# A change to a kernel

A Trainium2 kernel in raw Bass. Each change is traced through the code before it is run; then its result is given, and at the end why.

## The inputs

From the reference program:

~~~python
D_MODEL = 1024
BATCH = 1
SEQ = 256
DEPTH = 1
DEC_BATCH = 8
DEC_SEQ = 8
PAST_LEN = 2048
PAGE_SIZE = 128
D_CONV = D_MODEL // 2
CONV_WIDTH = 31
DN_HEADS = 4
DN_HEAD_DIM = 128
DN_WIDTH = DN_HEADS * DN_HEAD_DIM
SHORT_WIDTH = 4
DELTA_CHUNK = 64
N_EXPERTS = 32
TOP_K = 4
D_FF = D_MODEL
SWIGLU_LIMIT = 7.0
SWIGLU_ALPHA = 1.702
MOE_BLOCK = 128
EPS = 1e-6
D_IN = 2 * D_CONV + 4 * DN_WIDTH + 2 * DN_HEADS + 2 * D_MODEL
kernel_name = "hybrid_conformer_conv_gated_deltanet_moe_step"
_drawn_inputs = setup_inputs
def setup_inputs(seed: int = 0) -> dict:
    key = jax.random.key(seed)
    ks = jax.random.split(key, 32)
    f32 = jnp.float32
    def nrm(k, shape, scale):
        return jax.random.normal(k, shape, f32) * scale
    dt = jnp.exp(jax.random.uniform(ks[12], (DEPTH, DN_HEADS), f32)
                 * (np.log(0.1) - np.log(0.001)) + np.log(0.001))
    dt_bias = dt + jnp.log(-jnp.expm1(-dt))
    return {
        'x_prompt': nrm(ks[0], (BATCH, SEQ, D_MODEL), 1.0),
        'x_sample': nrm(ks[1], (DEC_BATCH, DEC_SEQ, D_MODEL), 1.0),
        'state_conv': nrm(ks[2], (DEPTH, DEC_BATCH, CONV_WIDTH - 1, D_CONV), 0.5),
        'state_short_conv': nrm(ks[3], (DEPTH, DEC_BATCH, SHORT_WIDTH - 1, 3 * DN_WIDTH), 1.0),
        'state_delta': nrm(ks[4], (DEPTH, DEC_BATCH, DN_HEADS, DN_HEAD_DIM, DN_HEAD_DIM), 0.05),
        'norm1_g': 1.0 + nrm(ks[5], (DEPTH, D_MODEL), 0.02),
        'w_in': nrm(ks[6], (DEPTH, D_MODEL, D_IN), D_MODEL ** -0.5),
        'conv_dw_w': nrm(ks[7], (DEPTH, CONV_WIDTH, D_CONV), CONV_WIDTH ** -0.5),
        'conv_dw_b': nrm(ks[8], (DEPTH, D_CONV), 0.02),
        'conv_ln_g': 1.0 + nrm(ks[9], (DEPTH, D_CONV), 0.02),
        'conv_ln_b': nrm(ks[10], (DEPTH, D_CONV), 0.02),
        'w_conv_out': nrm(ks[11], (DEPTH, D_CONV, D_MODEL), D_CONV ** -0.5),
        'short_conv_w': nrm(ks[13], (DEPTH, SHORT_WIDTH, 3 * DN_WIDTH), SHORT_WIDTH ** -0.5),
        'a_log': jnp.log(jax.random.uniform(ks[14], (DEPTH, DN_HEADS), f32, 1.0, 16.0)),
        'dt_bias': dt_bias,
        'delta_norm_g': 1.0 + nrm(ks[15], (DEPTH, DN_HEAD_DIM), 0.02),
        'w_delta_out': nrm(ks[16], (DEPTH, DN_WIDTH, D_MODEL), DN_WIDTH ** -0.5),
        'w_merge_out': nrm(ks[17], (DEPTH, D_MODEL, D_MODEL), D_MODEL ** -0.5),
        'norm2_g': 1.0 + nrm(ks[18], (DEPTH, D_MODEL), 0.02),
        'router_w': nrm(ks[19], (DEPTH, D_MODEL, N_EXPERTS), D_MODEL ** -0.5),
        'router_b': nrm(ks[20], (DEPTH, N_EXPERTS), 0.01),
        'w_gate_up': nrm(ks[21], (DEPTH, N_EXPERTS, D_MODEL, 2 * D_FF), D_MODEL ** -0.5),
        'b_gate_up': nrm(ks[22], (DEPTH, N_EXPERTS, 2 * D_FF), 0.01),
        'w_down': nrm(ks[23], (DEPTH, N_EXPERTS, D_FF, D_MODEL), D_FF ** -0.5),
        'b_down': nrm(ks[24], (DEPTH, N_EXPERTS, D_MODEL), 0.01),
        'final_norm_g': 1.0 + nrm(ks[25], (D_MODEL,), 0.02),
    }
def setup_inputs(seed=0):
    import zlib
    import numpy as np
    out = dict(_drawn_inputs(seed))
    spreads = {}
    factors = {'b_gate_up': 8.0, 'b_down': 8.0, 'final_norm_g': 2.796}
    for name, (base, spread) in spreads.items():
        noise = np.random.default_rng([zlib.crc32(name.encode()), seed]).standard_normal(out[name].shape)
        drawn = base * np.exp(spread * noise) if base else spread * noise
        out[name] = __import__('jax').numpy.asarray(drawn.astype(out[name].dtype))
    for name, factor in factors.items():
        out[name] = (out[name] * factor).astype(out[name].dtype)
    return out
~~~

## The kernel

This version passes the check below. Parts that the changes do not touch are left out, as marked.

~~~python
from contextlib import ExitStack
import numpy as np
import concourse.bass as bass
from concourse import mybir
ALU = mybir.AluOpType
ACT = mybir.ActivationFunctionType
F32 = mybir.dt.float32
I32 = mybir.dt.int32
U32 = mybir.dt.uint32
P = 128
D = 1024
KD = D // P
NP, NSEQ, TS = 256, 8, 8
NS = NSEQ * TS
N = NP + NS
TILES = [(0, 128), (128, 128), (256, 64)]
NT = len(TILES)
# ... lines 18 to 20 left out
H = 4
E = 32
SLOTS = 64
LATE = 32
LATER = (N - SLOTS) // LATE
EPS = 1e-6
# ... lines 27 to 32 stand in the diff
CEXT, SEXT = CPW + NSEQ * CSW, SPW + NSEQ * SSW
LEVELS = 7
SAMPLE_LEVELS = 3
Q_SCALE = P ** -0.5
BIAS_BANKS = [(6, 7), (4, 5)]
# ... lines 38 to 71 left out
class Steps:
    def __init__(self, sem, base=0):
        self.sem, self.base, self.n = sem, base, 0
    def done(self, instruction):
        instruction.then_inc(self.sem, 1)
        self.n += 1
    def wait(self, engine):
        engine.wait_ge(self.sem, self.base + self.n)
def hybrid_step(nc, xT, x_prompt, x_sample, w_main, w_ab, params, consts, conv_state, short_state,
# ... lines 81 to 83 left out
    with ExitStack() as ctx:
        made = {}
        def sem(name):
            if name not in made:
                made[name] = ctx.enter_context(nc.semaphore(name))
            return made[name]
        SIZE = 53200
        arena = ctx.enter_context(nc.sbuf_tensor("arena", [P, SIZE], F32))
        ps = ctx.enter_context(nc.psum_tensor("ps", [P, 8, 512], F32))
        def region(at, *shape):
            n = int(np.prod(shape))
            assert at + n <= SIZE, (at, shape)
            v = arena[:, at:at + n]
            if len(shape) == 1:
                return v
            names = "abcd"[:len(shape)]
            return v.rearrange(f"p ({' '.join(names)}) -> p {' '.join(names)}",
                               **{m: s for m, s in zip(names[1:], shape[1:])})
# ... lines 102 to 109 left out
        xs = take(NT, D)
        con_at = at[0]
        ident = take(P)
# ... lines 113 to 115 left out
        stat, stat_y, stat_t = take(NT), take(NT), take(NT)
# ... lines 117 to 130 left out
        gates = take(NT, E + 1)
# ... lines 132 to 136 left out
        def rows(t):
            return slice(0, P) if t < 2 else slice(P - NS, P)
# ... lines 139 to 143 left out
        hT = region(6656, KD, N)
# ... lines 145 to 169 left out
        s_decay = early(H, NSEQ)
        sm = early(NT, 8)
        ekl = early(NT, H)
# ... lines 173 to 211 stand in the diff
        def prm(name):
            o, w = PAR[name]
            return par[:, o:o + w]
        ones, cid = cst("ones"), cst("ident")
        levels = cst("levels").rearrange("p (l n) -> p l n", l=LEVELS)
        qT, kT, vT = qkv[:, 0:H], qkv[:, H:2 * H], qkv[:, 2 * H:3 * H]
# ... lines 218 to 223 left out
        def heads(b, rows, n):
            return ps[0:rows, b, :].rearrange("p (h n) -> p h n", h=H)[:, :, 0:n]
        def over(a, rows, *shape):
            return a.to_broadcast([rows, *shape])
        def tok(t):
            return slice(TILES[t][0], TILES[t][0] + TILES[t][1])
        block = ctx.enter_context(nc.Block())
        @block.sync
        def _(sp):
            sp.dma_start(x_fm, xT).then_inc(sem("ld_xT"), 16)
# ... lines 234 to 260 stand in the diff
                    sp.dma_start(gu[p][:, 2 * r:2 * r + 2], w_gate_up[bass.ds(e, 1), 2 * r * P:2 * (r + 1) * P, :]
                                 .rearrange("o (k p) n -> p (o k) n", p=P)).then_inc(sem(f"ld_gu{p}_{r}"), 16)
# ... lines 263 to 267 left out
            sp.wait_ge(sem("s_s_done"), H)
            sp.dma_start(bg, b_gate_up).then_inc(sem("ld_bg"), 16)
            for name, value in FRONT_STORES:
                sp.wait_ge(sem(name), value)
            load_gu(0, 0)
# ... lines 273 to 278 stand in the diff
            def released(e):
                sp.wait_ge(sem("y_mm"), e + 1)
                later = sp.value_load(flags[0:1, bass.ds(e * LATER, 1)], min_val=0, max_val=1)
                with sp.If(later):
                    with sp.Fori(0, LATER) as b:
                        f = sp.value_load(flags[0:1, bass.ds(e * LATER + b, 1)], min_val=0, max_val=1)
                        with sp.If(f):
                            sp.reg_add(blocks, blocks, 1)
                    sp.wait_ge(sem("late_y_mm"), sp.snap(blocks))
                    sp.sem_inc(sem("late_released"), 1)
            with sp.Fori(0, E // 2 - 1) as i:
                for p in range(2):
                    released(2 * i + p)
                    load_dn(2 * i + (p + 1))
# ... lines 293 to 300 stand in the diff
            pool.memset(cext[:, :, 0:CW - 1], 0.0).then_inc(sem("zeros"), 1)
# ... lines 302 to 306 left out
            pool.dma_start(xs[:, 0:2], x_prompt.rearrange("(t p) n -> p t n", p=P)).then_inc(sem("ld_x"), 16)
            pool.dma_start(xs[0:NS, 2], x_sample).then_inc(sem("ld_x"), 16)
            pool.dma_start(wco, w_conv_out.rearrange("(k p) n -> p k n", p=P)).then_inc(sem("ld_wco"), 16)
            pool.wait_ge(sem("glu"), 2 * CC)
            pool.wait_ge(sem("ld_hist"), 16 * (CC + NSEQ))
# ... lines 312 to 314 left out
            pool.wait_ge(sem("u_evac"), Z0)
# ... lines 316 to 329 stand in the diff
        def _(act):
            def root(y, v, count):
                act.wait_ge(sem("root_in"), count)
                act.activation(y, v, ACT.Sqrt).then_inc(sem("root_out"), 1)
            act.dma_start(par, params).then_inc(sem("ld_par"), 16)
            act.dma_start(con, consts).then_inc(sem("ld_con"), 16)
            act.dma_start(ident, consts[:, CON["ident"][0]:CON["ident"][0] + P]).then_inc(sem("ld_con"), 16)
# ... lines 337 to 340 left out
            root(rb_y, rb, 1)
# ... lines 342 to 348 stand in the diff
                    act.activation(csq[:, c - VAL0], src, ACT.Copy).then_inc(sem("u_evac"), 1)
                elif c < Z0:
                    act.activation(qext[:, c - Q0, SW - 1:SPW], src[:, 0:NP], ACT.Copy)
                    act.activation(qext_s[:, c - Q0, :, SW - 1:], seqs(src), ACT.Copy).then_inc(sem("u_evac"), 1)
                elif c < GA0:
                    act.activation(zs[:, c - Z0], src, ACT.Silu).then_inc(sem("u_evac"), 1)
                elif c < GB0:
                    act.activation(sgA[:, c - GA0], src, ACT.Sigmoid).then_inc(sem("u_evac"), 1)
                else:
                    act.activation(sgB[:, c - GB0], src, ACT.Sigmoid).then_inc(sem("u_evac"), 1)
            for c in range(MEAN_AT + 1):
                evacuate(c)
            act.wait_ge(sem("c_centred"), 1)
            act.activation(csq, cacc, ACT.Square).then_inc(sem("c_squared"), 1)
# ... lines 363 to 374 stand in the diff
            act.activation(x_fm, qkv[:, 0:2 * H], ACT.Square).then_inc(sem("qkv_act"), 1)
            act.wait_ge(sem("ld_par"), 16)
            act.activation(prm("a_log"), prm("a_log"), ACT.Exp).then_inc(sem("decay_act"), 1)
            root(head_y, head_ss, 3)
            act.wait_ge(sem("sp_in"), 1)
            act.activation(t2, t2, ACT.Exp, scale=-1.0).then_inc(sem("decay_act"), 1)
# ... lines 381 to 388 stand in the diff
                if t == 0:
                    act.wait_ge(sem("co_done"), 1)
                act.activation(eg[:, :, tok(t)], heads(0, P, n), ACT.Exp).then_inc(sem("eg_ready"), 1)
                act.wait_ge(sem("d_pre"), t + 1)
                act.activation(dT[0:n, :, tok(t)], dT[0:n, :, tok(t)], ACT.Exp).then_inc(sem("d_exp"), 1)
                act.wait_ge(sem("ekl_pre"), t + 1)
                act.activation(ekl[0:n, t], ekl[0:n, t], ACT.Exp).then_inc(sem("ekl_ready"), 1)
                act.wait_ge(sem("at_mm"), t + 1)
                act.activation(vb[0:n, t], heads(6, n, P), ACT.Copy).then_inc(sem("vb_ready"), 1)
            for t in range(NT):
                n = TILES[t][1]
                act.wait_ge(sem(f"inv_umm{t}"), 1)
                act.activation(tI[0:n, t, :, 0:n], heads(2 * t, n, n), ACT.Copy).then_inc(sem(f"inv_u{t}"), 1)
            for l in range(1, LEVELS):
                for t in range(NT):
                    if t == 2 and l >= SAMPLE_LEVELS:
                        continue
                    n = TILES[t][1]
                    act.wait_ge(sem(f"inv_umm{t}"), l + 1)
# ... lines 408 to 413 stand in the diff
            act.activation(oT[:, :, P:2 * P], heads(7, P, P), ACT.Copy).then_inc(sem("o_copied"), 1)
            act.wait_ge(sem("x_mm"), 1)
            act.wait_ge(sem("w2_read"), 1)
            xv = ps[:, 2, :].rearrange("p (h s a t) -> p h s a t", h=H, s=NSEQ, a=2)
# ... lines 418 to 421 left out
            act.activation(osq, oT, ACT.Square).then_inc(sem("o_squared"), 1)
            root(head_y, head_ss, 4)
            def square_x(t):
                n = TILES[t][1]
                act.wait_ge(sem("x2_done"), 2 * t + 2)
                if t:
                    act.wait_ge(sem("x2_ss"), t)
                act.activation(junk[0:n], xs[0:n, t], ACT.Square,
                               accum_out=stat[0:n, t:t + 1]).then_inc(sem("x2_ss"), 1)
                root(stat_y[0:n, t:t + 1], stat[0:n, t:t + 1], 5 + t)
            def exp_top(t):
                r = rows(t)
                act.wait_ge(sem("top_ready"), t + 1)
                act.activation(top[r, t, 0:4], top[r, t, 0:4], ACT.Exp,
                               bias=rsm[r, t:t + 1], accum_out=rsm[r, 4 + t:5 + t]).then_inc(sem("top_exp"), 1)
# ... lines 437 to 439 left out
            square_x(2)
# ... lines 441 to 449 stand in the diff
            act.activation(xt, ps[:, 3, :], ACT.Copy).then_inc(sem("xt_ready"), 1)
            act.wait_ge(sem("routed"), 1)
            with act.Fori(0, E // 2) as i:
                for p in range(2):
# ... lines 454 to 458 left out
                    act.activation(xt, ps[:, 3, :], ACT.Copy).then_inc(sem("xt_ready"), 1)
                    act.wait_ge(sem("t_mm"), e + 1)
                    act.activation(actT, heads(0, P, P), ACT.Copy).then_inc(sem("gt_ready"), 1)
                    if p:
                        act.activation(gT, ps[:, 1, 0:N], ACT.Copy).then_inc(sem("gt_ready"), 1)
                    act.wait_ge(sem("y_mm"), e + 1)
                    act.activation(ysb[SLOTS * p:SLOTS * (p + 1), 0], ps[0:SLOTS, 2, :], ACT.Copy)
                    act.activation(ysb[SLOTS * p:SLOTS * (p + 1), 1], ps[SLOTS:P, 2, :],
                                   ACT.Copy).then_inc(sem("y_ready"), 1)
                    later = act.value_load(flags[0:1, bass.ds(e * LATER, 1)], min_val=0, max_val=1)
                    with act.If(later):
                        with act.Fori(0, LATER) as b:
                            f = act.value_load(flags[0:1, bass.ds(e * LATER + b, 1)], min_val=0, max_val=1)
                            with act.If(f):
                                m = act.snap(blocks)
                                act.wait_ge(sem("late_x_gathered"), m + 1)
                                act.activation(xt[0:2 * LATE], ps[0:2 * LATE, 3, :],
                                               ACT.Copy).then_inc(sem("late_xt_ready"), 1)
# ... lines 477 to 480 left out
                                act.activation(actT[:, :, 0:2 * LATE], heads(1, P, 2 * LATE), ACT.Copy)
                                act.activation(late_g, ps[0:2 * LATE, 4, 0:N], ACT.Copy).then_inc(sem("late_gt_ready"), 1)
# ... lines 483 to 494 stand in the diff
                for t in range(NT):
                    for h in range(count):
                        c = 2 * H * t + h
                        i = pe.matmul(ps[0:TILES[t][1], bank, c:c + 1], squares[:, h, tok(t)], ones[:, 0:1],
# ... lines 499 to 512 left out
            def project(j, first=False):
                for k in range(KD):
                    if first:
                        pe.wait_ge(sem("h_ready"), k + 1)
                    i = pe.matmul(ps[:, j, 0:N], wring[:, j, k], hT[:, k], start=(k == 0), stop=(k == KD - 1))
                i.then_inc(sem("u_mm"), 1)
            def project_ring(c):
                for j in range(RING):
                    pe.wait_ge(sem(f"ld_w{j}"), 16 * (c // RING) + 16)
                    pe.wait_ge(sem("u_evac"), c + (j - RING + 1))
                    project(j)
            for j in range(RING):
                pe.wait_ge(sem(f"ld_w{j}"), 16)
                project(j, first=(j == 0))
            with pe.Fori(1, MEAN_AT // RING) as i:
                for j in range(RING):
                    pe.wait_ge(sem(f"ld_w{j}"), 16 * i + 16)
                    pe.wait_ge(sem("u_evac"), RING * i + (j - RING + 1))
# ... lines 531 to 544 left out
            for m in range(KD):
                if m < 4:
                    pe.wait_ge(sem("u_evac"), MEAN_AT + RING + m + 1)
                else:
                    pe.wait_ge(sem("co_evac"), m - 3)
# ... lines 550 to 556 left out
            for t in range(NT):
                n = TILES[t][1]
                for k in range(KD):
# ... lines 560 to 571 stand in the diff
            pe.wait_ge(sem("qk_norm"), 2)
            pe.wait_ge(sem("g_ready"), 1)
            pe.wait_ge(sem("decay_act"), 4)
            pe.wait_ge(sem("co_evac"), KD)
            for t in range(NT):
                n = TILES[t][1]
# ... lines 578 to 605 stand in the diff
                    n = TILES[t][1]
# ... lines 607 to 614 left out
                for t in range(NT):
# ... lines 616 to 619 left out
                    for h in range(H):
                        i = pe.matmul(heads(2 * t + 1, n, n)[:, h], u_sb[0:n, t, h, 0:n], tT[0:n, t, h, 0:n],
                                      start=True, stop=True)
                    for h in range(H):
# ... lines 624 to 629 stand in the diff
                i = pe.matmul(heads(6, P, P)[:, h], tT[:, 0, h], vb[:, 0, h], start=True, stop=True)
# ... lines 631 to 678 left out
            head_squares(H, osq, 0, sem("on_mm"))
            pe.wait_ge(sem("head_root"), 2)
            spread_heads(0, H, sem("on_mm"))
            pe.wait_ge(sem("og_ready"), 1)
            pe.wait_ge(sem("ld_wdo"), 16)
# ... lines 684 to 689 left out
                i.then_inc(sem("do_mm"), 1)
# ... lines 691 to 704 left out
                    pe.wait_ge(sem("s_s_done"), h)
# ... lines 706 to 722 left out
            pe.wait_ge(sem("ld_wm"), 32)
# ... lines 724 to 733 left out
            pe.wait_ge(sem("x2_done"), 2)
# ... lines 735 to 738 left out
            pe.wait_ge(sem("x2_done"), 4)
            route(1)
            turn_h2(2)
# ... lines 742 to 774 stand in the diff
                    for c in range(2):
                        m = pe.matmul(ps[slots * c:slots * (c + 1), 3, :], pk[rows(t), t, 0:slots],
# ... lines 777 to 814 left out
            pe.wait_ge(sem("ld_bg"), 16)
# ... lines 816 to 822 stand in the diff
                    e = 2 * i + p
# ... lines 824 to 828 left out
                    if p == 0:
                        pe.wait_ge(sem("y_ready"), e + 1)
                        combine(0, *pair, sem("c_mm"))
                        combine(1, *pair, sem("c_mm"))
# ... lines 833 to 841 left out
                    if p == 0:
                        pe.wait_ge(sem("added"), 6 * i + 2)
                        combine(2, *pair, sem("c_mm"))
# ... lines 845 to 869 left out
            pe.wait_ge(sem("y_ready"), E + 1)
            combine(0, *pair, sem("c_mm"))
            combine(1, *pair, sem("c_mm"))
            pe.wait_ge(sem("added"), 3 * E + 2)
            combine(2, *pair, sem("c_mm"))
        @block.vector
        def _(dve):
# ... lines 877 to 880 left out
            tt, ts, stt, cp = dve.tensor_tensor, dve.tensor_scalar, dve.scalar_tensor_tensor, dve.tensor_copy
            def root(y, v, temp, count):
                dve.wait_ge(sem("root_out"), count)
                link(dve.reciprocal(y, y))
                link(tt(temp, y, y, ALU.mult))
                link(stt(out=temp, in0=temp, scalar=-0.5, in1=v, op0=ALU.mult, op1=ALU.mult))
                link(stt(out=y, in0=temp, scalar=1.5, in1=y, op0=ALU.add, op1=ALU.mult))
            def head_sums(n, bank, scale):
                for r, t in ((P, slice(0, 2)), (NS, slice(2, 3))):
                    src = ps[0:r, bank, 2 * H * t.start:2 * H * t.stop].rearrange("p (t n) -> p t n", n=2 * H)
# ... lines 891 to 893 left out
                i.then_inc(sem("root_in"), 1)
# ... lines 895 to 900 left out
            ts(rb, ps[:, 4, 0:N], 1.0 / D, EPS, ALU.mult, ALU.add).then_inc(sem("root_in"), 1)
# ... lines 902 to 908 left out
                dve.wait_ge(sem("u_evac"), VAL0 + j + 1)
# ... lines 910 to 939 left out
            dve.wait_ge(sem("u_evac"), Z0)
# ... lines 941 to 949 left out
            ts(rb, ps[:, 5, 0:N], 1.0 / (CC * P), EPS, ALU.mult, ALU.add).then_inc(sem("root_in"), 1)
# ... lines 951 to 956 left out
                tt(mixed[:, m], ps[:, m % 4, 0:N], sgA[:, m], ALU.mult).then_inc(sem("co_evac"), 1)
# ... lines 958 to 966 left out
            stt(out=t2, in0=t1, scalar=-1.0, in1=t1, op0=ALU.mult, op1=ALU.max).then_inc(sem("sp_in"), 1)
            dve.wait_ge(sem("decay_act"), 2)
            ts(t2, t2, 1.0, None, ALU.add).then_inc(sem("sp_in"), 1)
# ... lines 970 to 979 left out
            dve.memset(stat, 0.0).then_inc(sem("co_done"), 1)
            for t in range(NT):
                n = TILES[t][1]
                dve.wait_ge(sem("prep_mm"), t + 1)
                tt(kbT[:, :, tok(t)], heads(1, P, n), kT[:, :, tok(t)], ALU.mult).then_inc(sem("kb1"), 1)
                step.done(cp(sm[0:n, t], ps[0:n, 2, 0:8]))
                tt(vbT[:, :, tok(t)], heads(1, P, n), vT[:, :, tok(t)], ALU.mult).then_inc(sem("kb_ready"), 1)
                step.wait(dve)
                dve.wait_ge(sem("eg_ready"), t + 1)
                for h in range(H):
                    i = ts(dT[0:n, h, tok(t)], heads(0, n, n)[:, h], sm[0:n, t, h:h + 1], 0.0,
                           ALU.subtract, ALU.min)
                    if h < H - 1:
# ... lines 993 to 1006 stand in the diff
            step.wait(dve)
            for t in range(NT):
                n = TILES[t][1]
                link(tt(mT[0:n, t, :, 0:n], aT[0:n, :, tok(t)], over(levels[0:n, 0, 0:n].unsqueeze(1), n, H, n), ALU.mult))
# ... lines 1011 to 1030 left out
            cp(vnew[:, 0], heads(6, P, P)).then_inc(sem("v_ready"), 1)
            dve.wait_ge(sem("s_mm"), 1)
            cp(s_p, heads(0, P, P)).then_inc(sem("s_p_done"), 1)
# ... lines 1034 to 1062 left out
            dve.wait_ge(sem("on_mm"), 1)
# ... lines 1064 to 1068 left out
            dve.wait_ge(sem("on_mm"), 2)
            tt(oT, oT, ps[:, 0:H, 0:N], ALU.mult).then_inc(sem("og_ready"), 1)
            for m in range(KD):
                dve.wait_ge(sem("do_mm"), m + 1)
# ... lines 1073 to 1089 left out
                i.then_inc(sem("s_s_done"), 1)
            def residual(t, c, src):
                part = xs[0:TILES[t][1], t, c * 512:(c + 1) * 512]
                tt(part, part, src, ALU.add).then_inc(sem("x2_done"), 1)
            def norm(t):
                n, col = TILES[t][1], slice(t, t + 1)
                dve.wait_ge(sem("x2_ss"), t + 1)
                ts(stat[0:n, col], stat[0:n, col], 1.0 / D, EPS, ALU.mult, ALU.add).then_inc(sem("root_in"), 1)
# ... lines 1098 to 1118 left out
                cp(topf[r, t], topi[r, t]).then_inc(sem("top_ready"), 1)
            def weights(t):
                r = rows(t)
                dve.wait_ge(sem("top_ready"), t + 1)
# ... lines 1123 to 1133 left out
                        i.then_inc(sem("gates_ready"), 1)
                        dve.wait_ge(sem("gates_ready"), t + 1)
# ... lines 1136 to 1167 left out
            weights(1)
            largest(2)
# ... lines 1170 to 1180 stand in the diff
                step.done(stt(out=pos[r, t, 0:E], in0=ps[r, 1, t * E:(t + 1) * E], scalar=1.0, in1=mask[r, t],
                              op0=ALU.add, op1=ALU.mult))
            step.wait(dve)
# ... lines 1184 to 1186 left out
            step.wait(dve)
# ... lines 1188 to 1196 left out
            def select(e, p):
                cp(sel[p], over(ident_on[:, bass.ds(e * 4, 4)].unsqueeze(2), P, 4, SLOTS)).then_inc(sem("sel_ready"), 1)
            def move_x(out, slots, mm, ready, i):
                dve.wait_ge(mm, i)
                src = ps[:, 3, 0:8 * slots].rearrange("p (j c s) -> p j c s", j=4, c=2)
# ... lines 1202 to 1205 left out
            def clamp(n, gate, mm, clamped, i):
                dve.wait_ge(mm, i + 1)
                ts(tmp[0:n], gate, LIMIT, None, ALU.min).then_inc(clamped, 1)
            def swiglu(n, upper, sig, ready, chain, i):
# ... lines 1210 to 1212 left out
                ts(actb[0:n], upper, -LIMIT, LIMIT, ALU.max, ALU.min).then_inc(chain, 1)
                dve.wait_ge(chain, 2 * i + 2)
                stt(out=actb[0:n], in0=actb[0:n], scalar=1.0, in1=tmp[0:n], op0=ALU.add, op1=ALU.mult).then_inc(ready, 1)
            def add(t, mm, done, i):
                n = TILES[t][1]
                dve.wait_ge(mm, NT * i + (t + 1))
                for c in range(2):
                    part = xs[0:n, t, c * 512:(c + 1) * 512]
                    tt(part, part, ps[0:n, COMBINE_BANKS[t][c], :], ALU.add).then_inc(done, 1)
            first = lambda r: iota[r, 0:SLOTS]
            place(0, first, SLOTS, sem("p_ready"))
            select(0, 0)
# ... lines 1225 to 1241 stand in the diff
                    dve.wait_ge(sem("x_gathered"), e + 1)
                    place(e + 1, first, SLOTS, sem("p_ready"))
# ... lines 1244 to 1247 left out
                    if p == 0:
                        add(0, sem("c_mm"), sem("added"), i)
                    move_x(xg[1 - p], SLOTS, sem("xg_mm"), sem("xg_ready"), e + 2)
                    if p == 0:
                        add(1, sem("c_mm"), sem("added"), i)
                        add(2, sem("c_mm"), sem("added"), i)
                    later = dve.value_load(flags[0:1, bass.ds(e * LATER, 1)], min_val=0, max_val=1)
                    with dve.If(later):
                        with dve.Fori(0, LATER) as b:
                            f = dve.value_load(flags[0:1, bass.ds(e * LATER + b, 1)], min_val=0, max_val=1)
                            with dve.If(f):
# ... lines 1259 to 1263 left out
                                weigh(e, lambda t: pk[rows(t), t, LATE:2 * LATE], its)
                                clamp(2 * LATE, ps[0:2 * LATE, 0, :], sem("late_h_mm"), sem("late_clamped"), m)
                                swiglu(2 * LATE, ps[2 * LATE:4 * LATE, 0, :], sem("late_sig"),
                                       sem("late_act_ready"), sem("late_swiglu_step"), m)
# ... lines 1268 to 1284 stand in the diff
       ("state_delta", (NSEQ, H, P, P)), ("w_conv_out", (CC * P, D)), ("w_delta_out", (H * P, D)),
       ("w_merge_out", (D, D)), ("router_w", (D, E)), ("w_gate_up", (E, D, 2 * D)),
       ("b_gate_up", (P, 4 * P)), ("w_down", (E, D, D)), ("b_down", (E, D)), ("final_g", (D,))]
OUTS = [("y_prompt", (NP, D)), ("y_sample", (NS, D)), ("conv_p", (P, CC, CW - 1)),
# ... lines 1289 to 1317 left out
def kernel(**inputs):
# ... lines 1319 to 1333 left out
    def rows(a, lead):
        a = a.reshape(P, a.shape[1], lead, a.shape[-1])
        return np.ascontiguousarray(a.transpose(2, 3, 1, 0).reshape(1, lead, a.shape[-1], -1))
# ... lines 1337 to 1339 left out
~~~

## The check

Each version is built for the chip and then run in the instruction-level simulator with its race detector on. The run must end, and the outputs must be finite and agree with the reference within bounds. A version can fail by a data race, a semaphore race, a deadlock, NaN or inf, wrong values, a read of memory that it has not written, or a refusal by the build. The simulator fills memory that was never written with NaN and refuses most reads of bytes that still belong to an earlier tile.

## Change 1, to the kernel above

~~~diff
--- before.py
+++ after.py
@@ -27,6 +27,7 @@
 LIMIT, ALPHA = 7.0, 1.702
 GATE0, VAL0, Q0, K0, V0, Z0, GA0, GB0, NCH = 0, 4, 8, 12, 16, 20, 24, 32, 40
 RING = 4
+LAST_PARTS = [0, 6, 12, 17, 22, 27, 32]
 MEAN_AT = NCH - 3 * RING
 CPW, CSW = CW - 1 + NP, CW - 1 + TS
 SPW, SSW = SW - 1 + NP, SW - 1 + TS
@@ -173,39 +174,40 @@
         assert f[0] <= base, f[0]
         wco = s0.rearrange("p a b -> p (a b)").rearrange("p (k n) -> p k n", k=CC)
         wdo = region(15416, H, D)
+        wlast = region(15416, RING, KD, P)
         dT = region(0, H, N)
         kbT = region(1280, H, N)
         kq = region(2560, 2, H, N)
         vbT = region(5120, H, N)
-        eg = region(6400, H, N)
-        aT = region(7680, H, N)
-        scT = region(8960, H, N)
-        tI = region(10240, NT, H, P)
-        tT = region(11776, NT, H, P)
-        u_sb = region(13312, NT, H, P)
+        eg = region(9216, H, N)
+        aT = region(10496, H, N)
+        scT = region(11776, H, N)
+        tI = region(0, NT, H, P)
+        tT = region(13056, NT, H, P)
         vb, mT, kg, w_sb, vnew = (region(late_at + n * NT * H * P, NT, H, P) for n in range(5))
         w2T = region(late_at + NT * H * P, H, NS)
-        s_p = region(14848, H, P)
-        oT = region(1280, H, N)
-        osq = region(7680, H, N)
-        vm = region(10240, NSEQ, P)
-        wm = [region(2560 + k * D, D) for k in range(5)] + [region(11776 + k * D, D) for k in range(3)]
+        u_sb = vnew
+        s_p = region(14592, H, P)
+        oT = region(10496, H, N)
+        osq = region(0, H, N)
+        vm = region(8704, NSEQ, P)
+        wm = [region(2560 + k * D, D) for k in range(6)] + [region(11776 + k * D, D) for k in range(2)]
         h2T = region(0, KD, N)
         rw = region(14848, KD, E)
         late_ones, late_before = region(15104, P), region(15232, P)
         late_later, late_bias = region(15360, LATER), region(15368, E)
-        bdn = region(7680, D)
-        gmT = region(8960, N)
-        logit = region(9280, NT, E)
-        top = region(9376, NT, 8)
-        topi = region(9400, NT, 8).bitcast(U32)
-        topf = region(9424, NT, 8)
-        hot = region(9448, E)
-        rsm = region(9480, 64)
-        mask = region(9544, NT, E)
+        bdn = region(10496, D)
+        gmT = region(9728, N)
+        logit = region(10048, NT, E)
+        top = region(10144, NT, 8)
+        topi = region(10168, NT, 8).bitcast(U32)
+        topf = region(10192, NT, 8)
+        hot = region(10216, E)
+        rsm = region(10248, 64)
+        mask = region(10312, NT, E)
         junk = region(late_at + 3 * NT * H * P, D)
-        fg = region(0, D)
-        yout = region(2048, NT, D)
+        fg = region(KD * 2 * D, D)
+        yout = region(KD * 2 * D + D, NT, D)
         def cst(name, rows=P):
             o, w = CON[name]
             return con[0:rows, o:o + w]
@@ -234,27 +236,30 @@
             sp.dma_start(wab, w_ab).then_inc(sem("ld_ab"), 16)
             for j in range(RING):
                 sp.dma_start(wring[:, j], w_main[j]).then_inc(sem(f"ld_w{j}"), 16)
-            with sp.Fori(1, NCH // RING) as i:
+            with sp.Fori(1, NCH // RING - 1) as i:
                 for j in range(RING):
                     sp.wait_ge(sem("u_mm"), i * RING + (j - RING + 1))
                     sp.dma_start(wring[:, j], w_main[bass.ds(i * RING + j, 1)].rearrange(
                         "o p k n -> (o p) k n")).then_inc(sem(f"ld_w{j}"), 16)
             sp.wait_ge(sem("short_done"), 1)
             sp.wait_ge(sem("qext_out"), 16 * (1 + NSEQ))
-            sp.dma_start(wdo, w_delta_out.rearrange("(k p) n -> p k n", p=P)).then_inc(sem("ld_wdo"), 16)
+            for j in range(RING):
+                sp.dma_start(wlast[:, j], w_main[NCH - RING + j]).then_inc(sem(f"ld_w{j}"), 16)
             sp.wait_ge(sem("co_mm"), KD)
             sp.dma_start(s0, state_delta.rearrange("s h k v -> k (s h) v")).then_inc(sem("ld_s0"), 16)
+            sp.wait_ge(sem("u_mm"), NCH)
+            sp.dma_start(wdo, w_delta_out.rearrange("(k p) n -> p k n", p=P)).then_inc(sem("ld_wdo"), 16)
             sp.wait_ge(sem("o_done"), 1)
             sp.wait_ge(sem("s_p_out"), 16)
             w_merge = w_merge_out.rearrange("(k p) n -> p k n", p=P)
-            sp.dma_start(region(2560, 5, D), w_merge[:, 0:5]).then_inc(sem("ld_wm"), 16)
-            sp.dma_start(region(11776, 3, D), w_merge[:, 5:8]).then_inc(sem("ld_wm"), 16)
+            sp.dma_start(region(2560, 6, D), w_merge[:, 0:6]).then_inc(sem("ld_wm"), 16)
+            sp.dma_start(region(11776, 2, D), w_merge[:, 6:8]).then_inc(sem("ld_wm"), 16)
             sp.dma_start(rw, router_w.rearrange("(k p) n -> p k n", p=P)).then_inc(sem("ld_rw"), 16)
             for out, name in ((late_ones, "ones"), (late_before, "before"), (late_later, "later")):
                 o, w = CON[name]
                 sp.dma_start(out, consts[:, o:o + w]).then_inc(sem("ld_rw"), 16)
             sp.dma_start(late_bias, params[:, PAR["router_b"][0]:PAR["router_b"][0] + E]).then_inc(sem("ld_rw"), 16)
-            sp.wait_ge(sem("on_mm"), 1)
+            sp.wait_ge(sem("do_mm"), KD)
             sp.dma_start(bdn[0:E], b_down).then_inc(sem("ld_rw"), 16)
             def load_gu(e, p):
                 for r in range(KD // 2):
@@ -273,6 +278,7 @@
             sp.wait_ge(sem("m_mm"), 2 * NT - 1)
             load_dn(0)
             sp.wait_ge(sem("routed"), 1)
+            sp.wait_ge(sem("bd_mm"), 2 * NT)
             load_gu(1, 1)
             blocks = sp.alloc_register("sp_blocks")
             sp.reg_mov(blocks, 0)
@@ -293,8 +299,12 @@
                     load_gu(2 * i + (p + 2), p)
             released(E - 2)
             load_dn(E - 1)
-            released(E - 1)
             sp.dma_start(fg, final_g.rearrange("(o n) -> o n", o=1).to_broadcast([P, D])).then_inc(sem("ld_bg"), 16)
+            for t in range(NT):
+                sp.wait_ge(sem("y_out"), t + 1)
+                out = y_prompt[t * P:(t + 1) * P] if t < 2 else y_sample
+                sp.dma_start(out, yout[0:TILES[t][1], t]).then_inc(sem("y_stored"), 16)
+            sp.wait_ge(sem("y_stored"), 16 * NT)
         @block.gpsimd
         def _(pool):
             pool.memset(unit, 1.0).then_inc(sem("zeros"), 1)
@@ -316,14 +326,17 @@
             pool.dma_start(short_p, qext[:, :, SPW - (SW - 1):SPW]).then_inc(sem("qext_out"), 16)
             for s in range(NSEQ):
                 pool.dma_start(short_s[:, :, s], qext_s[:, :, s, TS:]).then_inc(sem("qext_out"), 16)
+            for t in range(NT):
+                pool.wait_ge(sem("eg_ready"), t + 1)
+                pool.wait_ge(sem("kb1"), t + 1)
+                pool.tensor_tensor(kq[:, 0, :, tok(t)], kbT[:, :, tok(t)], eg[:, :, tok(t)],
+                                   ALU.mult).then_inc(sem("kq_ready"), 1)
+                pool.tensor_tensor(kq[:, 1, :, tok(t)], qT[:, :, tok(t)], eg[:, :, tok(t)],
+                                   ALU.mult).then_inc(sem("kq_ready"), 1)
             pool.wait_ge(sem("s_p_done"), 2)
             pool.dma_start(delta_p.rearrange("h k v -> k h v"), s_p).then_inc(sem("s_p_out"), 16)
             pool.wait_ge(sem("s_s_done"), H)
             pool.dma_start(delta_s.rearrange("s h k v -> k (s h) v"), s0).then_inc(sem("s_s_out"), 16)
-            pool.wait_ge(sem("y_out"), NT)
-            pool.dma_start(y_prompt.rearrange("(t p) n -> p t n", p=P), yout[:, 0:2]).then_inc(sem("y_stored"), 16)
-            pool.dma_start(y_sample, yout[0:NS, 2]).then_inc(sem("y_stored"), 16)
-            pool.wait_ge(sem("y_stored"), 32)
             for name, value in FRONT_STORES:
                 pool.wait_ge(sem(name), value)
         @block.scalar
@@ -342,7 +355,7 @@
             act.wait_ge(sem("x_norm_mm"), 1)
             def evacuate(c):
                 act.wait_ge(sem("u_mm"), c + 1)
-                src = ps[:, c % 4, 0:N]
+                src = ps[:, c % 4 if c < NCH - RING else 6 + c % 2, 0:N]
                 if c < VAL0:
                     act.activation(sg[:, c], src, ACT.Sigmoid).then_inc(sem("u_evac"), 1)
                 elif c < Q0:
@@ -363,12 +376,14 @@
             for c in range(MEAN_AT + 1, MEAN_AT + RING):
                 evacuate(c)
             root(rb_y, rb, 2)
-            for c in range(MEAN_AT + RING, MEAN_AT + 2 * RING):
+            for c in range(MEAN_AT + RING, MEAN_AT + RING + 2):
                 evacuate(c)
             act.wait_ge(sem("c_normed"), 1)
             for j in range(CC):
                 act.activation(cacc[:, j], cacc[:, j], ACT.Silu, scale=prm("ln_g")[:, j:j + 1],
                                bias=prm("ln_b")[:, j:j + 1]).then_inc(sem("c_act"), 1)
+            for c in range(MEAN_AT + RING + 2, MEAN_AT + 2 * RING):
+                evacuate(c)
             act.wait_ge(sem("short_done"), 1)
             act.activation(qkv, qkv, ACT.Silu).then_inc(sem("qkv_act"), 1)
             act.wait_ge(sem("qkv_act"), 1)
@@ -381,8 +396,6 @@
             act.wait_ge(sem("sp_in"), 2)
             act.activation(t2, t2, ACT.Ln).then_inc(sem("decay_act"), 1)
             act.activation(beta, ab[:, :, H:2 * H], ACT.Sigmoid).then_inc(sem("decay_act"), 1)
-            for c in range(MEAN_AT + 2 * RING, NCH):
-                evacuate(c)
             for t in range(NT):
                 n = TILES[t][1]
                 act.wait_ge(sem("prep_mm"), t + 1)
@@ -408,6 +421,8 @@
                     if l > 1:
                         act.wait_ge(sem(f"inv_tmm{t}"), l - 1)
                     act.activation(u_sb[0:n, t, :, 0:n], heads(2 * t, n, n), ACT.Copy).then_inc(sem(f"inv_u{t}"), 1)
+                for c in range(LAST_PARTS[l - 1] // KD, LAST_PARTS[l] // KD):
+                    evacuate(NCH - RING + c)
             act.wait_ge(sem("o_mm"), 1)
             act.activation(oT[:, :, 0:P], heads(7, P, P), ACT.Copy).then_inc(sem("o_copied"), 1)
             act.wait_ge(sem("o_mm"), 2)
@@ -441,9 +456,9 @@
             exp_top(1)
             exp_top(2)
             act.wait_ge(sem("gates_mm"), 1)
-            act.activation(gmT[0:E, 0:NP], ps[0:E, 3, 0:NP], ACT.Copy).then_inc(sem("gmT_ready"), 1)
+            act.activation(gmT[0:E, 0:NP], ps[0:E, 0, 0:NP], ACT.Copy).then_inc(sem("gmT_ready"), 1)
             act.wait_ge(sem("gates_mm"), 2)
-            act.activation(gmT[0:E, NP:N], ps[0:E, 3, NP:N], ACT.Copy).then_inc(sem("gmT_ready"), 1)
+            act.activation(gmT[0:E, NP:N], ps[0:E, 0, NP:N], ACT.Copy).then_inc(sem("gmT_ready"), 1)
             blocks = act.alloc_register("act_blocks")
             act.reg_mov(blocks, 0)
             act.wait_ge(sem("x_gathered"), 1)
@@ -483,12 +498,12 @@
                                 act.wait_ge(sem("late_y_mm"), m + 1)
                                 act.activation(late_y, ps[0:2 * LATE, 2, :], ACT.Copy).then_inc(sem("late_y_ready"), 1)
                                 act.reg_add(blocks, blocks, 1)
-            act.wait_ge(sem("all_added"), 1)
             for t in range(NT):
                 n = TILES[t][1]
+                act.wait_ge(sem("added"), 3 * E + 2 * (t + 1))
                 act.activation(yout[0:n, t], xs[0:n, t], ACT.Square,
                                accum_out=stat[0:n, t:t + 1]).then_inc(sem("x2_ss"), 1)
-            root(stat_y, stat, 8)
+                root(stat_y[0:n, t:t + 1], stat[0:n, t:t + 1], 8 + t)
         @block.tensor
         def _(pe):
             def head_squares(count, squares, bank, done):
@@ -560,12 +575,7 @@
                     i = pe.matmul(ps[0:n, 5, 8 * t:8 * t + 8], hT[:, k, tok(t)], wab[:, k],
                                   start=(k == 0), stop=(k == KD - 1))
             i.then_inc(sem("ab_mm"), 1)
-            for j in range(RING):
-                pe.wait_ge(sem(f"ld_w{j}"), 16 * (NCH // RING))
-                pe.wait_ge(sem("co_evac"), KD - RING + j + 1)
-                project(j)
             pe.wait_ge(sem("head_root"), 1)
-            pe.wait_ge(sem("u_evac"), NCH)
             pe.wait_ge(sem("g_ready"), 1)
             spread_heads(0, H, sem("qk_mm"))
             spread_heads(H, 2 * H, sem("qk_mm"))
@@ -578,28 +588,43 @@
                 incl = cst("incl") if t < 2 else cst("incl_s", NS)
                 same = ones if t < 2 else cst("same_s", NS)
                 if t:
-                    pe.wait_ge(sem("prep_read"), t)
-                    pe.wait_ge(sem("vb_ready"), t)
+                    pe.wait_ge(sem("d_pre"), t)
+                    pe.wait_ge(sem("eg_ready"), t)
                 for h in range(H):
                     pe.matmul(heads(0, P, n)[:, h], over(gd[0:n, t, h:h + 1], n, P), incl, start=True, stop=True)
                     pe.matmul(heads(1, P, n)[:, h], over(beta[0:n, t, h:h + 1], n, P), cid[0:n, 0:n],
                               start=True, stop=True)
-                    pe.transpose(heads(5, n, P)[:, h], kT[:, h, tok(t)], cid)
+                    pe.transpose(heads((5, 7, 5)[t], n, P)[:, h], kT[:, h, tok(t)], cid)
                 pe.matmul(ps[0:n, 2, 0:H], incl, gd[0:n, t], start=True, stop=True)
                 pe.matmul(ps[0:n, 2, H:2 * H], same, gd[0:n, t], start=True, stop=True).then_inc(sem("prep_mm"), 1)
                 pe.wait_ge(sem("kb_ready"), t + 1)
+                if t:
+                    pe.wait_ge(sem("prep_read"), t)
+                    pe.wait_ge(sem("vb_ready"), t)
                 for h in range(H):
                     pe.matmul(heads(3, n, n)[:, h], kT[:, h, tok(t)], kbT[:, h, tok(t)], start=True, stop=True)
                     pe.matmul(heads(4, n, n)[:, h], kT[:, h, tok(t)], qT[:, h, tok(t)], start=True, stop=True)
                     i = pe.transpose(heads(6, n, P)[:, h], vbT[:, h, tok(t)], cid)
                 i.then_inc(sem("at_mm"), 1)
+            def project_last(first, end):
+                for m in range(first, end):
+                    j, k = m // KD, m % KD
+                    if k == 0:
+                        pe.wait_ge(sem(f"ld_w{j}"), 16 * (NCH // RING))
+                        if j >= 2:
+                            pe.wait_ge(sem("u_evac"), NCH - RING + j - 1)
+                    i = pe.matmul(ps[:, 6 + j % 2, 0:N], wlast[:, j, k], hT[:, k], start=(k == 0), stop=(k == KD - 1))
+                    if k == KD - 1:
+                        i.then_inc(sem("u_mm"), 1)
             for t in range(NT):
                 n = TILES[t][1]
                 pe.wait_ge(sem("inv_init"), t + 1)
                 for h in range(H):
                     i = pe.transpose(heads(2 * t, n, n)[:, h], tT[0:n, t, h, 0:n], cid[0:n, 0:n])
                 i.then_inc(sem(f"inv_umm{t}"), 1)
+            pe.wait_ge(sem("vb_ready"), NT)
             for l in range(1, LEVELS):
+                project_last(LAST_PARTS[l - 1], LAST_PARTS[l])
                 for t in range(NT):
                     if t == 2 and l >= SAMPLE_LEVELS:
                         continue
@@ -624,6 +649,8 @@
                         i = pe.matmul(heads(2 * t, n, n)[:, h], tT[0:n, t, h, 0:n], u_sb[0:n, t, h, 0:n],
                                       start=True, stop=True)
                     i.then_inc(sem(f"inv_tmm{t}"), 1)
+            pe.wait_ge(sem("kq_ready"), 2 * NT)
+            pe.wait_ge(sem("u_evac"), NCH)
             pe.wait_ge(sem("inv_t0"), LEVELS - 1)
             pe.wait_ge(sem("vb_ready"), NT)
             for h in range(H):
@@ -742,33 +769,31 @@
             pe.wait_ge(sem("top_ready"), 1)
             route(2)
             def turn_gates(t):
-                return pe.transpose(ps[0:E, 3, tok(t)], gates[rows(t), t, 0:E], ident[rows(t), rows(t)])
+                return pe.transpose(ps[0:E, 0, tok(t)], gates[rows(t), t, 0:E], ident[rows(t), rows(t)])
             def bias(t, c, out):
                 pe.matmul(out, gmT[0:E, tok(t)], bdn[0:E, c * 512:(c + 1) * 512],
                           start=True, stop=True).then_inc(sem("bd_mm"), 1)
+            pe.wait_ge(sem("x2_done"), 6)
             pe.wait_ge(sem("gates_ready"), 2)
             turn_gates(0)
             turn_gates(1).then_inc(sem("gates_mm"), 1)
-            pe.wait_ge(sem("gmT_ready"), 1)
-            pe.wait_ge(sem("s_s_done"), H)
-            for t in range(2):
-                for c in range(2):
-                    bias(t, c, ps[:, BIAS_BANKS[t][c], :])
-            pe.wait_ge(sem("gates_ready"), NT)
-            for t in range(NT):
-                n = TILES[t][1]
+            pe.wait_ge(sem("top_ready"), NT)
+            def earlier(t):
                 for u in range(t):
-                    pe.matmul(ps[rows(t), 1, t * E:(t + 1) * E], late_ones[:, 0:n], mask[:, u], start=(u == 0), stop=False)
+                    pe.matmul(ps[rows(t), 1, t * E:(t + 1) * E], late_ones[:, 0:TILES[t][1]], mask[:, u],
+                              start=(u == 0), stop=False)
                 pe.matmul(ps[rows(t), 1, t * E:(t + 1) * E], late_before[rows(t), rows(t)], mask[rows(t), t],
                           start=(t == 0), stop=True)
+            earlier(0)
+            earlier(1)
+            pe.wait_ge(sem("gates_ready"), NT)
+            earlier(2)
             for t in range(NT):
                 i = pe.matmul(ps[:, 1, NT * E:(NT + 1) * E], late_ones[rows(t)], mask[rows(t), t],
                               start=(t == 0), stop=(t == NT - 1))
             i.then_inc(sem("slots_mm"), 1)
+            pe.wait_ge(sem("gmT_ready"), 1)
             turn_gates(2).then_inc(sem("gates_mm"), 1)
-            pe.wait_ge(sem("gmT_ready"), 2)
-            for c in range(2):
-                bias(2, c, ps[NS * c:NS * (c + 1), 0, :])
             def gather(slots, ready, done, i):
                 pe.wait_ge(ready, i)
                 for t in range(NT):
@@ -816,7 +841,13 @@
             blocks = pe.alloc_register("pe_blocks")
             pe.reg_mov(blocks, 0)
             gather(SLOTS, sem("p_ready"), sem("x_gathered"), 1)
+            for t in range(2):
+                for c in range(2):
+                    bias(t, c, ps[:, BIAS_BANKS[t][c], :])
             turn_x(SLOTS, sem("xt_ready"), sem("xg_mm"), 1)
+            pe.wait_ge(sem("gmT_ready"), 2)
+            for c in range(2):
+                bias(2, c, ps[NS * c:NS * (c + 1), 2, :])
             pe.wait_ge(sem("routed"), 1)
             with pe.Fori(0, E // 2) as i:
                 for p in range(2):
@@ -993,14 +1024,11 @@
                         step.done(i)
                 i.then_inc(sem("d_pre"), 1)
                 tt(ekl[0:n, t], sm[0:n, t, H:2 * H], sm[0:n, t, 0:H], ALU.subtract).then_inc(sem("ekl_pre"), 1)
-                dve.wait_ge(sem("kb1"), t + 1)
-                step.done(tt(kq[:, 0, :, tok(t)], kbT[:, :, tok(t)], eg[:, :, tok(t)], ALU.mult))
-                step.done(tt(kq[:, 1, :, tok(t)], qT[:, :, tok(t)], eg[:, :, tok(t)], ALU.mult))
                 dve.wait_ge(sem("d_exp"), t + 1)
                 incl = cst("incl") if t < 2 else cst("incl_s", NS)
                 link(tt(dT[0:n, :, tok(t)], dT[0:n, :, tok(t)], over(incl.unsqueeze(1), n, H, n), ALU.mult))
                 dve.wait_ge(sem("ekl_ready"), t + 1)
-                step.done(tt(kg[0:n, t], heads(5, n, P), over(ekl[0:n, t].unsqueeze(2), n, H, P), ALU.mult))
+                step.done(tt(kg[0:n, t], heads((5, 7, 5)[t], n, P), over(ekl[0:n, t].unsqueeze(2), n, H, P), ALU.mult))
                 dve.wait_ge(sem("at_mm"), t + 1)
                 step.done(tt(aT[0:n, :, tok(t)], heads(3, n, n), dT[0:n, :, tok(t)], ALU.mult))
                 tt(scT[0:n, :, tok(t)], heads(4, n, n), dT[0:n, :, tok(t)], ALU.mult).then_inc(sem("prep_read"), 1)
@@ -1170,11 +1198,6 @@
             weights(2)
             step.done(dve.memset(gT, 0.0))
             step.done(dve.memset(ysb, 0.0))
-            for t in range(2):
-                for c in range(2):
-                    dve.wait_ge(sem("bd_mm"), 2 * t + c + 1)
-                    part = xs[:, t, c * 512:(c + 1) * 512]
-                    step.done(tt(part, part, ps[:, BIAS_BANKS[t][c], :], ALU.add))
             dve.wait_ge(sem("slots_mm"), 1)
             for t in range(NT):
                 r = rows(t)
@@ -1225,17 +1248,19 @@
             fl3 = flags[0:1].rearrange("p (e b) -> p e b", b=LATER)
             link(tt(fl3, over(ps[0:1, 1, NT * E:(NT + 1) * E].unsqueeze(2), 1, E, LATER),
                     over(late_later[0:1].unsqueeze(1), 1, E, LATER), ALU.is_gt))
-            for c in range(2):
-                dve.wait_ge(sem("bd_mm"), 5 + c)
-                part = xs[0:NS, 2, c * 512:(c + 1) * 512]
-                step.done(tt(part, part, ps[NS * c:NS * (c + 1), 0, :], ALU.add))
-            step.wait(dve)
-            dve.memset(stat_y, 0.0).then_inc(sem("y_ready"), 1)
             dve.memset(stat, 0.0).then_inc(sem("routed"), 1)
             dve.wait_ge(sem("routed"), 1)
             blocks = dve.alloc_register("dve_blocks")
             dve.reg_mov(blocks, 0)
             move_x(xg[0], SLOTS, sem("xg_mm"), sem("xg_ready"), 1)
+            for t in range(NT):
+                for c in range(2):
+                    dve.wait_ge(sem("bd_mm"), 2 * t + c + 1)
+                    part = xs[0:TILES[t][1], t, c * 512:(c + 1) * 512]
+                    step.done(tt(part, part, ps[:, BIAS_BANKS[t][c], :] if t < 2 else ps[NS * c:NS * (c + 1), 2, :],
+                                 ALU.add))
+            step.wait(dve)
+            dve.memset(stat_y, 0.0).then_inc(sem("y_ready"), 1)
             with dve.Fori(0, E // 2) as i:
                 for p in range(2):
                     e = 2 * i + p
@@ -1268,17 +1293,20 @@
                                 for t in range(NT):
                                     add(t, sem("late_c_mm"), sem("late_added"), m)
                                 dve.reg_add(blocks, blocks, 1)
-            for t in range(NT):
-                add(t, sem("c_mm"), sem("added"), E // 2)
-            dve.memset(stat, 0.0).then_inc(sem("all_added"), 1)
+            def final_norm(t):
+                n, col = TILES[t][1], slice(t, t + 1)
+                dve.wait_ge(sem("x2_ss"), NT + t + 1)
+                ts(stat[0:n, col], stat[0:n, col], 1.0 / D, EPS, ALU.mult, ALU.add).then_inc(sem("root_in"), 1)
+                root(stat_y[0:n, col], stat[0:n, col], stat_t[0:n, col], 8 + t)
+                stt(out=yout[0:n, t], in0=xs[0:n, t], scalar=stat_y[0:n, col], in1=fg[0:n],
+                    op0=ALU.mult, op1=ALU.mult).then_inc(sem("y_out"), 1)
+            add(0, sem("c_mm"), sem("added"), E // 2)
+            add(1, sem("c_mm"), sem("added"), E // 2)
             dve.wait_ge(sem("ld_bg"), 32)
-            dve.wait_ge(sem("x2_ss"), 2 * NT)
-            ts(stat, stat, 1.0 / D, EPS, ALU.mult, ALU.add).then_inc(sem("root_in"), 1)
-            root(stat_y, stat, stat_t, 8)
-            for t in range(NT):
-                n = TILES[t][1]
-                stt(out=yout[0:n, t], in0=xs[0:n, t], scalar=stat_y[0:n, t:t + 1], in1=fg[0:n],
-                    op0=ALU.mult, op1=ALU.mult).then_inc(sem("y_out"), 1)
+            final_norm(0)
+            add(2, sem("c_mm"), sem("added"), E // 2)
+            final_norm(1)
+            final_norm(2)
 INS = [("xT", (P, KD, N)), ("x_prompt", (NP, D)), ("x_sample", (NS, D)),
        ("w_main", (NCH, P, KD, P)), ("w_ab", (P, KD, 8)), ("params", (P, NPAR)), ("consts", (P, NCON)),
        ("conv_state", (P, CC, NSEQ, CW - 1)), ("short_state", (P, QC, NSEQ, SW - 1)),
~~~

### Trace

1. Hunks in order.
 - LAST_PARTS is a new constant.
 - Layout: `wlast` sits over `wdo`. `eg`, `aT`, `scT`, `tI`, `tT`, `u_sb`, `s_p`, `oT`, `osq`, `vm`, `wm`, `bdn`, the routing buffers, `fg` and `yout` move.
 - sync: the ring loop is one trip shorter, `wlast` is loaded, `wdo` waits `u_mm`, `bdn` waits `do_mm`, a `bd_mm` wait is added, `released(E - 1)` goes and the y stores arrive.
 - gpsimd: it now computes `kq` and increments `kq_ready`; its y stores go.
 - scalar: banks 6/7 for the last four chunks, whose evacuations move into the level loop; `gmT` is read from bank 0; the final squares run per tile.
 - tensor: `project_last`, looser waits in the prep loop, bank 7 for the t=1 kT transpose, and bias matmuls moved to after the gather.
 - vector: the `kq` operations go, the bias adds move, and `final_norm` runs per tile.

2. Do the weight-load counts agree? `Fori(1, NCH // RING - 1)` runs i = 1..8, so each `ld_w{j}` holds 16*9 after chunk 35. The `wlast` DMA makes it 160, equal to `16 * (NCH // RING)`. `wlast` is 4*8*128 = 4096 columns, 15416..19512, exactly `wdo`'s 4*1024. `wdo` is loaded after `u_mm` reaches 40, so after the last reader.

3. Can `project_last` and the evacuations deadlock?
 - PE parts: l=1 takes m 0..5, l=2 6..11, l=3 12..16, l=4 17..21, l=5 22..26, l=6 27..31.
 - Chunk 36 ends at m=7 in l=2. Scalar evacuates c=0 after its l=2 copies (12//8=1), c=1 after l=3 (17//8=2), c=2 after l=5, c=3 after l=6.
 - j=2 starts at m=16 in l=3 and waits `u_evac` 37, which scalar's l=2 tail gives. j=3 starts at m=24 in l=5 and waits 38, from l=3. Banks 6+j%2 match `6 + c % 2`.
 
 No cycle.

4. Are banks 6 and 7 free there? Bank 6 is last read by the `vb` copies, closed by `pe.wait_ge(sem("vb_ready"), NT)`. Bank 7 held the t=1 kT transpose, read by the `kg` multiply. That precedes `step.wait(dve)` on vector, and the PE later waits `inv_init`. The level matmuls use banks 0..5. Closed.

5. Prep loop at t=1. Bank 0 is read by the `eg` activation and the dT `ts`; waits `eg_ready` 1 and `d_pre` 1 cover both. Bank 1 readers end at `kb_ready`. Bank 2's `sm` copy is ahead of `d_pre` on vector's FIFO queue. Bank 5 at t=2 follows the t=1 wait on `prep_read` 1, issued behind `kg` of t=0. Removing `co_evac` before `spread_heads` leaves `head_root` and `g_ready`. Their vector lines are left out, though the printed co loop stands above the printed softplus lines.

6. `kq` on gpsimd: SBUF operands only, which is legal; the Trainium skill bars that engine from PSUM alone. It waits `eg_ready` t+1 and `kb1` t+1, so its inputs are written. Who protects those inputs from being overwritten? The reader of `kbT` for the `kq` products used to be vector, covered by `step.done`/`step.wait`. Now the only signal is `kq_ready`, a name this diff introduces. Every use is therefore printed: the two increments on gpsimd, and `pe.wait_ge(sem("kq_ready"), 2 * NT)` after the whole level loop.

7. What overwrites `kbT` (columns 1280..2560) earlier?
 - `tI = region(0, NT, H, P)` spans 3*4*128 = 1536 columns, 0..1536. That covers the dead `dT` (0..1280) and runs 256 columns into `kbT`.
 - Tile t=2, h=2 starts at 2*512 + 2*128 = 1280; h=3 at 1408. The writer is `act.activation(tI[0:n, t, :, 0:n], heads(2 * t, n, n), ACT.Copy)` with n=64: partitions 0..63, columns 1280..1344 and 1408..1472.
 - gpsimd's `kbT[:, :, tok(0)]` reads h=0 at 1280..1408, and `tok(1)` reads 1408..1536. Both overlap.

8. Is there an order between them? The scalar write waits `inv_umm2` ≥ 1, from the PE after `inv_init` 3, from vector after the prep loop. Vector waits on scalar and PE there; its former `kq` steps are removed and no `kq_ready` wait replaces them. Between the `kq` operations and `s_p_done` gpsimd signals nothing else. So no path leads from its `kbT` reads to the `tI` write. gpsimd may still be behind: its two-input elementwise rate is about half of vector's, and the Trainium skill's SBUF page says a vector instruction with two SBUF inputs can lock it out. In a likely schedule the t=0 and t=1 products finish before t=2 is inverted, so values would probably be right, but nothing enforces it.

9. Other overlaps.
 - `hT` (6656..9216) stays clear of `eg` at 9216 and `vbT` ending at 6400.
 - `vm` (8704..9728) covers `hT`'s tail and part of `eg`. Its printed dependence is behind the PE's `kq_ready` and `u_evac` NCH waits.
 - `wm` (2560..8704 and 11776..13824) is loaded after `o_done`.
 - `bdn` over `oT` follows `do_mm` KD.
 - `rw` over `s_p` follows `s_p_out`.
 - `u_sb` shares `vnew`, written by vector only after the inverse.

10. Bias: `bd_mm` reaches 6 before `load_gu(1, 1)`. The bias matmuls need `gmT_ready`, which does not depend on `routed`, so SP's waits resolve. Bank-2 ordering against the first y matmul rests on lines left out.

11. Final phase. `added` is 6*16 = 96 after the loop, then 98, 100, 102, as scalar waits. `stat` was zeroed at `routed`. `root_in` 8, 9, 10 match `8 + t`. `add(2)` needs combine 2, which needs `added` 98, already met. SP stores each tile after `y_out` t+1. `fg` at 16384 appears to be the even expert's buffer, since `load_gu(0, 0)` is issued while 0..16384 is in use; the `gu` line is left out. Its last reader is then closed by `released(E - 2)`.

12. Weighing: counts, banks and deadlocks close. One unordered pair stands: gpsimd reads `kbT` while scalar may write `tI` for t=2, with no semaphore between. Since the check runs a race detector, the forecast is a data race there. The remaining doubt is that timing may separate the two, if the detector is forgiving.

Verdict before the run: it fails with a data race (chance of passing: 20 in 100).

### Result

The version failed with a semaphore race.

~~~text
SemaphoreRace: SP (I-105) increments semaphore 102:ld_w0 from 144 to 160 and is not ordered after PE (I-1034)'s wait for it >= 144, which can be met by SP (I-72) (incremented it to 144) and also by this update: on hardware the wait may pass after either.
~~~

## Trying a fix

The message says that SP's DMA raising `ld_w0` from 144 to 160 is not ordered after the PE's wait for 144. The ring loop now ends at i = 8, so its chunk 32 load brings `ld_w0` to 16*9 = 144, and the 160 comes from `sp.dma_start(wlast[:, j], ...)`. That load waits only for `short_done` and `qext_out`; neither orders it behind the PE's wait for chunk 32. The removed trip i = 9 waited for `u_mm` 33 + j, which did. The shortened `Fori` together with the new load sets it off, for all four j. A repair must restore `u_mm` 33 + j before each load; waiting for 36 at once would also do, but later. Step 8's `kbT`/`tI` pair is likewise an unsupplied order and is mended too: scalar waits for `kq_ready` before the t = 2 write.

~~~diff
--- before.py
+++ after.py
@@ -245,4 +245,5 @@
             sp.wait_ge(sem("qext_out"), 16 * (1 + NSEQ))
             for j in range(RING):
+                sp.wait_ge(sem("u_mm"), NCH - 2 * RING + j + 1)
                 sp.dma_start(wlast[:, j], w_main[NCH - RING + j]).then_inc(sem(f"ld_w{j}"), 16)
             sp.wait_ge(sem("co_mm"), KD)
@@ -412,4 +413,6 @@
                 n = TILES[t][1]
                 act.wait_ge(sem(f"inv_umm{t}"), 1)
+                if t == 2:
+                    act.wait_ge(sem("kq_ready"), 2 * NT)
                 act.activation(tI[0:n, t, :, 0:n], heads(2 * t, n, n), ACT.Copy).then_inc(sem(f"inv_u{t}"), 1)
             for l in range(1, LEVELS):
~~~

`u_mm` reaches 33 + j only after the PE has passed its wait for 144 on `ld_w{j}`, so each increment to 160 is ordered. Chunks 32 to 35 do not need `wlast`, so no cycle is expected. The scalar wait for `kq_ready` 6 needs only prep-loop signals that scalar and vector have already given. The remaining risk is a second fault behind the first, chiefly bank 2 between the bias adds and the first y matmul, on left-out lines. Chance of passing: 60 in 100.

The patched version passed the check.

The run confirms that no race is left that the check sees; the patched version was not run on a chip. The `u_mm` wait cures the fault and gives up the earlier issue of the `wlast` loads; that PE projects chunks 32 to 35 without needing `wlast` rests on left-out calls. The try's sentence that a repair must restore `u_mm` 33 + j was too strict: SP could also wait for `ld_w{j}` to reach 144 before each load, which orders the increment to 160 after the increments that PE's wait counts. No run tested the `kq_ready` wait alone. It could also stand on the PE before the `inv_umm2` transposes.

## Why change 1 failed

The rule is that an increment which a wait did not count is safe when it is ordered after the wait, or after the increments that the wait counted. It follows from the wait being for at least a count. Before the change, the wait for the chunk's matmul, needed there to reuse `wring[:, j]`, supplied that order for the semaphore as well.

A chip could be harmed. The Trainium skill's DMA page states that with two DMAs in flight on one semaphore, the later one's early engine completions can fill the earlier one's count, so PE could read `wring[:, 0]` before chunk 32 has landed (not run).

The trace in hindsight. Step 2 went wrong. It took a correct total, 160, for a correct order and never asked what PE had consumed when SP issued the `wlast` loads. The shortened loop showed it: the dropped trip also carried `sp.wait_ge(sem("u_mm"), i * RING + (j - RING + 1))`, and the two waits left before those loads do not count `u_mm`. The new buffer removes the `wring` reuse but keeps the semaphore. Step 12 carried the slip on when it said that the counts close and that one unordered pair stands.

Steps 6 to 8 describe a different fault, and their arithmetic recounts correctly: `tI` ends at 1536 and `kbT` starts at 1280. The run stopped on the semaphore, so no run shows that race. The patched version does not have it, since scalar waits for `kq_ready` before it writes `tI` for t = 2.

To carry over. When a DMA is moved out of a loop to a new buffer but keeps its semaphore, check that its issue still comes after the consumer's wait for the previous load on that semaphore, or after the increments that this wait counts, not only that the final count agrees.
